# A change to a kernel

A Trainium2 kernel in Tile. Each change is traced through the code before it is run; then its result is given, and at the end why.

## The inputs

From the reference program:

~~~python
D_MODEL = 1024
BATCH = 1
SEQ = 2048
DEPTH = 1
CTX_LEN = 256
GRID_W = 64
W_CONV = D_MODEL
W_LRU = D_MODEL
LRU_BLOCKS = 8
LRU_BW = W_LRU // LRU_BLOCKS
CONV_A_WIDTH = 3
CONV_B_WIDTH = 4
LRU_C = 8.0
RMS_EPS = 1e-6
PROJ_WIDTHS = (W_CONV, W_CONV, W_CONV, W_CONV, W_LRU, W_LRU, D_MODEL, D_MODEL)
SPLIT_POINTS = tuple(int(v) for v in np.cumsum(PROJ_WIDTHS)[:-1])
D_IN = int(sum(PROJ_WIDTHS))
kernel_name = "hybrid_shortconv_rglru_dit_block"
_drawn_inputs = setup_inputs
def setup_inputs(seed: int = 0) -> dict:
    key = jax.random.key(seed)
    ks = jax.random.split(key, 20)
    f32 = jnp.float32
    nrm = lambda k, shape, s: jax.random.normal(k, shape, f32) * s
    x = nrm(ks[0], (BATCH, SEQ, D_MODEL), 1.0)
    c = nrm(ks[1], (BATCH, D_MODEL), 1.0)
    ctx = nrm(ks[2], (BATCH, CTX_LEN, D_MODEL), 1.0)
    c_ctx = nrm(ks[3], (D_MODEL,), 1.0)
    w_ada = nrm(ks[4], (DEPTH, D_MODEL, 3 * D_MODEL), D_MODEL ** -0.5)
    b_ada = nrm(ks[5], (DEPTH, 3 * D_MODEL), 0.02)
    norm_g = 1.0 + nrm(ks[6], (DEPTH, D_MODEL), 0.05)
    w_in = nrm(ks[7], (DEPTH, D_MODEL, D_IN), D_MODEL ** -0.5)
    conv3_w = nrm(ks[8], (DEPTH, CONV_A_WIDTH, W_CONV), CONV_A_WIDTH ** -0.5)
    conv4_w = nrm(ks[9], (DEPTH, CONV_B_WIDTH, W_LRU), CONV_B_WIDTH ** -0.5)
    conv4_b = nrm(ks[10], (DEPTH, W_LRU), 0.02)
    lru_wr = nrm(ks[11], (DEPTH, 2, LRU_BLOCKS, LRU_BW, LRU_BW), LRU_BW ** -0.5)
    lru_br = nrm(ks[12], (DEPTH, 2, W_LRU), 0.02)
    lru_wi = nrm(ks[13], (DEPTH, 2, LRU_BLOCKS, LRU_BW, LRU_BW), LRU_BW ** -0.5)
    lru_bi = nrm(ks[14], (DEPTH, 2, W_LRU), 0.02)
    a_pow = jax.random.uniform(ks[15], (DEPTH, 2, W_LRU), f32, 0.9, 0.999)
    base = a_pow ** (1.0 / LRU_C)
    lru_lambda = jnp.log(base) - jnp.log1p(-base)
    w_out_a = nrm(ks[16], (DEPTH, W_CONV, D_MODEL), W_CONV ** -0.5)
    w_out_b = nrm(ks[17], (DEPTH, W_LRU, D_MODEL), W_LRU ** -0.5)
    w_o = nrm(ks[18], (DEPTH, D_MODEL, D_MODEL), D_MODEL ** -0.5)
    final_g = 1.0 + nrm(ks[19], (D_MODEL,), 0.05)
    return {"x": x, "c": c, "ctx": ctx, "c_ctx": c_ctx, "w_ada": w_ada, "b_ada": b_ada,
            "norm_g": norm_g, "w_in": w_in, "conv3_w": conv3_w, "conv4_w": conv4_w,
            "conv4_b": conv4_b, "lru_wr": lru_wr, "lru_br": lru_br, "lru_wi": lru_wi,
            "lru_bi": lru_bi, "lru_lambda": lru_lambda, "w_out_a": w_out_a,
            "w_out_b": w_out_b, "w_o": w_o, "final_g": final_g}
def setup_inputs(seed=0):
    import zlib
    import numpy as np
    out = dict(_drawn_inputs(seed))
    spreads = {}
    factors = {'ctx': 10.762, 'lru_br': 26.868, 'lru_bi': 8.0}
    for name, (base, spread) in spreads.items():
        noise = np.random.default_rng([zlib.crc32(name.encode()), seed]).standard_normal(out[name].shape)
        drawn = base * np.exp(spread * noise) if base else spread * noise
        out[name] = __import__('jax').numpy.asarray(drawn.astype(out[name].dtype))
    for name, factor in factors.items():
        out[name] = (out[name] * factor).astype(out[name].dtype)
    return out
~~~

## The kernel

This version passes the check below. Lines that stand in the diff are not repeated here, as marked.

~~~python
from contextlib import ExitStack
import concourse.bass as bass
import concourse.tile as tile
from concourse import mybir
from concourse._compat import with_exitstack
F32 = mybir.dt.float32
F32R = mybir.dt.float32r
AF = mybir.ActivationFunctionType
ALU = mybir.AluOpType
PSUM = bass.MemoryType.PSUM
P = 128
D = 1024
K = D // P
SEQ = 2048
CTX = 256
T = 512
NT = SEQ // T
ROW = 64
EPS = 1e-6
PARAMS = (("g", K), ("bada", 3 * K), ("w3", 3 * K), ("w4", 4 * K), ("b4", K), ("br", 2 * K),
# ... lines 21 to 27 stand in the diff
    def load(dst, src):
        nc.sync.dma_start(out=dst, in_=src)
    def stt(o, a, s, b, op0, op1, **kw):
        dve.scalar_tensor_tensor(o, a, s, b, op0=op0, op1=op1, **kw)
    M, AD, SU = ALU.mult, ALU.add, ALU.subtract
    ps = ctx.enter_context(tc.tile_pool(name="ps", bufs=6, space=PSUM))
    bd = ctx.enter_context(tc.tile_pool(name="bd", bufs=2, space=PSUM))
    cst = ctx.enter_context(tc.tile_pool(name="cst", bufs=1))
    big = ctx.enter_context(tc.tile_pool(name="big", bufs=4))
    wp = ctx.enter_context(tc.tile_pool(name="wp", bufs=2))
    def acc(name):
        return ps.tile([P, T], F32, tag="acc", name=name)
    h_dram = tc.dram_tile([2, P, K, T], F32, name="h_dram")
    pk_dram = tc.dram_tile([K, 2, P, 3, T], F32, name="pk_dram")
    yl_dram = tc.dram_tile([K, NT, P, T], F32, name="yl_dram")
    pa_dram = tc.dram_tile([K, NT, P, T], F32, name="pa_dram")
# ... lines 44 to 49 stand in the diff
        o += n
    def col(nme, j):
        return pv[nme][:, j:j + 1]
    ones = cst.tile([P, P], F32, name="ones")
    dve.memset(ones, 1.0)
    epsd = cst.tile([P, 1], F32, name="epsd")
    dve.memset(epsd, EPS)
    sc = cst.tile([P, K, 2], F32, name="sc")
    A(sc[:, :, 0], pv["c"], AF.Sigmoid)
    A(sc[:, :, 1], pv["cc"], AF.Sigmoid)
    dve.tensor_mul(sc[:, :, 0], sc[:, :, 0], pv["c"])
    dve.tensor_mul(sc[:, :, 1], sc[:, :, 1], pv["cc"])
    ns = cst.tile([P, 2 * K], F32, name="ns")
    hs = cst.tile([P, 2 * K], F32, name="hs")
# ... lines 64 to 87 stand in the diff
            order += [win[4 * K + c], win[2 * K + c], win[c], win[K + c], win[3 * K + c]]
        order += [win[6 * K + d] for d in range(K)]
        order += [woa[d] for d in range(K)]
    for hf in range(2):
        order += [win[5 * K + c] for c in range(K)]
# ... lines 93 to 100 stand in the diff
        for a, b in ((wh, xh), (wl, xh), (wh, xl)):
# ... lines 102 to 125 stand in the diff
    def bcast_sum(src):
        a = acc("ss")
        n = src.shape[-1]
        pe.matmul(a[:, :n], ones, src, start=True, stop=True)
        return a[:, :n]
    def pq(tag, name, dt=F32R):
# ... lines 132 to 158 stand in the diff
        q = s0.tile([P, 2 * K], F32, name="q")
        stt(t0, lam, -1.0, lam, M, ALU.max)
        A(t0, t0, AF.Exp, scale=-1.0)
        dve.tensor_scalar(q, t0, 2.0, None, op0=AD)
        dve.reciprocal(q, q)
        dve.tensor_mul(q, q, t0)
        dve.tensor_mul(t0, q, q)
        dve.memset(t1, 1.0 / 19)
        for j in range(17, 0, -2):
            dve.tensor_mul(t1, t1, t0)
            dve.tensor_scalar(t1, t1, 1.0 / j, None, op0=AD)
        dve.tensor_mul(t1, t1, q)
        dve.tensor_scalar(q, lam, -1.0, 0.0, op0=M, op1=ALU.max)
# ... lines 172 to 323 stand in the diff
                        dve.tensor_copy(st[:, c, 0:1], pk[:, 2, T - 1:T])
                        if half == 1:
                            for tt in (1, 0):
                                pk = S[tt]
                                init = st[:, c, 1:2] if tt else S[1][:, 1, 0:1]
                                scan(pk[:, 1, ::-1], pk[:, 0, ::-1], pk[:, 1, ::-1], init)
# ... lines 330 to 512 stand in the diff
    import concourse.tile as _tile
    from concourse import mybir as _mybir
    from concourse.bass_utils import run_bass_kernel_spmd as _run
    g = {k: _np.asarray(v) for k, v in inputs.items()}
    def cols(v):
        return v.reshape(-1, P).T
    def blocks(w):
        return w.reshape(K, P, -1, P).transpose(2, 1, 0, 3)
    par = _np.concatenate([cols(v) for v in (
# ... lines 522 to 531 stand in the diff
        "wgate": wa[:, 2 * D:].T.reshape(K, P, D),
        "crow": g["c"].reshape(1, D),
        "win": blocks(g["w_in"][0]),
        "woa": blocks(g["w_out_a"][0]),
        "wob": blocks(g["w_out_b"][0]),
        "wo": blocks(g["w_o"][0]),
        "lru": lw.transpose(2, 3, 0, 1, 4).reshape(K, P, 4, P),
    }
    feed = {k: _np.ascontiguousarray(v) for k, v in feed.items()}
    nc = _bacc.Bacc("TRN2", target_bir_lowering=False, num_devices=1)
    args = [nc.dram_tensor(k, v.shape, _mybir.dt.from_np(v.dtype), kind="ExternalInput").ap()
            for k, v in feed.items()]
    o = nc.dram_tensor("outT", (K, P, SEQ), F32, kind="ExternalOutput").ap()
    with _tile.TileContext(nc) as tc:
        trunk(tc, *args, o)
    r = _run(nc, [feed], core_ids=[0])
    y = r.results[0]["outT"]
    return _np.ascontiguousarray(y.reshape(D, SEQ).T).reshape(1, SEQ, D)
~~~

## The check

Each version is built for the chip and then run in the instruction-level simulator with its race detector on. The run must end, and the outputs must be finite and agree with the reference within bounds. A version can fail by a data race, a semaphore race, a deadlock, NaN or inf, wrong values, a read of memory that it has not written, or a refusal by the build. The simulator fills memory that was never written with NaN and refuses most reads of bytes that still belong to an earlier tile. Tile gives a tile its slot at its first write; tiles of one tag take their slots in the order in which the code first writes them, while other ready work may be reordered; a deadlock over slots is found when the kernel is built.

## Change 1, to the kernel above

~~~diff
--- before.py
+++ after.py
@@ -21,7 +21,7 @@
           ("bi", 2 * K), ("lam", 2 * K), ("fg", K), ("c", K), ("cc", K))
 NPAR = sum(n for _, n in PARAMS)
 @with_exitstack
-def trunk(ctx: ExitStack, tc: tile.TileContext, par, xT, ctxT, wada, wgate, crow, win, woa, wob, wo, lru, out):
+def trunk(ctx: ExitStack, tc: tile.TileContext, par, eye2, xT, ctxT, wada, wgate, crow, win, woa, wob, wo, lru, out):
     nc = tc.nc
     act, dve, pe = nc.scalar, nc.vector, nc.tensor
     A = act.activation
@@ -44,6 +44,8 @@
     ctx.enter_context(tc.manual_schedule())
     pr = cst.tile([P, NPAR], F32, name="pr")
     load(pr, par)
+    eye = cst.tile([2, 2], F32, name="eye")
+    load(eye, eye2)
     pv, o = {}, 0
     for nme, n in PARAMS:
         pv[nme] = pr[:, o:o + n]
@@ -64,24 +66,6 @@
     st = cst.tile([P, K, 2], F32, name="st")
     ab = cst.tile([P, 2, 2, K], F32, name="ab")
     gate = cst.tile([P, K], F32, name="gate")
-    class Stream:
-        def __init__(self, srcs):
-            self.srcs, self.raw, self.hl = srcs, {}, {}
-        def fetch(self, i):
-            if i < len(self.srcs) and i not in self.raw:
-                r = wp.tile([P, K, P], F32, tag="wr", name=f"wr{i}")
-                load(r, self.srcs[i])
-                self.raw[i] = r
-        def split(self, i):
-            if i >= len(self.srcs):
-                return
-            self.fetch(i)
-            hi = wp.tile([P, K, P], F32R, tag="wh", name=f"wh{i}")
-            lo = wp.tile([P, K, P], F32R, tag="wl", name=f"wl{i}")
-            A(hi, self.raw[i], AF.Copy)
-            dve.tensor_sub(lo, self.raw[i], hi)
-            self.hl[i] = (hi, lo)
-            self.fetch(i + 1)
     order = []
     for hf in range(2):
         for c in range(K):
@@ -93,8 +77,24 @@
         order += [win[7 * K + d] for d in range(K)]
         order += [wob[d] for d in range(K)]
         order += [wo[d] for d in range(K)]
-    ws = Stream(order)
-    pos = [0]
+    raws, parts, special = {}, {}, {}
+    def fetch(i):
+        if i < len(order) and i not in raws:
+            raws[i] = wp.tile([P, K, P], F32, tag="wr", name=f"wr{i}")
+            load(raws[i], order[i])
+    def split(i):
+        if i >= len(order):
+            return
+        fetch(i)
+        if i in special:
+            hi, lo = special[i]()
+        else:
+            hi = wp.tile([P, K, P], F32R, tag="wh", name=f"wh{i}")
+            lo = wp.tile([P, K, P], F32R, tag="wl", name=f"wl{i}")
+        A(hi, raws[i], AF.Copy)
+        dve.tensor_sub(lo, raws[i], hi)
+        parts[i] = (hi, lo)
+        fetch(i + 1)
     def gemm(dst, w, x):
         (wh, wl), (xh, xl) = w, x
         n = 0
@@ -102,24 +102,13 @@
             for k in range(K):
                 pe.matmul(dst, a[:, k, :], b[:, k, :], start=n == 0, stop=n == 3 * K - 1)
                 n += 1
-    def block(x, after, mid=None, pre=None):
-        i = pos[0]
-        pos[0] += 1
-        w = ws.hl.pop(i)
-        if pre:
-            pre(ws.raw[i])
-        for t in range(2):
-            a = acc(f"a{i}_{t}")
-            gemm(a, w, x[t])
-            if t == 0:
-                ws.split(i + 1)
-            if mid:
-                mid(t)
-            after(t, a)
-        ws.raw.pop(i)
+    def unit(i, t, x):
+        a = acc(f"a{i}_{t}")
+        gemm(a, parts[i], x[t])
+        return a
     def rsq(dst, ss, tmp):
-        A(dst, ss, AF.Sqrt, bias=epsd, scale=1.0 / D)
-        dve.reciprocal(dst, dst)
+        A(dst, ss, AF.Ln, bias=epsd, scale=1.0 / D)
+        A(dst, dst, AF.Exp, scale=-0.5)
         stt(tmp, dst, -0.5 / D, dst, M, M)
         stt(tmp, ss, D * EPS, tmp, AD, M)
         stt(dst, tmp, 1.5, dst, AD, M)
@@ -132,27 +121,35 @@
         return big.tile([P, K, T], dt, tag=tag, name=name)
     def pair(tag, name):
         return [(pq(tag, f"{name}{t}h"), pq(tag, f"{name}{t}l")) for t in range(2)]
-    def mod(x, k, v=0):
-        dve.tensor_scalar(x, x, ab[:, v, 0, k:k + 1], ab[:, v, 1, k:k + 1], op0=M, op1=AD)
+    lag = []
+    def flush():
+        while lag:
+            lag.pop(0)()
     def put(dst, k, x):
-        A(dst[0][:, k, :], x, AF.Copy)
-        dve.tensor_sub(dst[1][:, k, :], x, dst[0][:, k, :])
+        hi, lo = dst[0][:, k, :], dst[1][:, k, :]
+        A(hi, x, AF.Copy)
+        lag.append(lambda: dve.tensor_sub(lo, x, hi))
+    def put_h(dst, k, x):
+        hi, lo = dst[0][:, k, :], dst[1][:, k, :]
+        b = ab[:, 0, 1, k:k + 1]
+        A(hi, x, AF.Identity, bias=b)
+        lag.append(lambda: stt(lo, x, b, hi, AD, SU))
+    def mod(x, rs, k, v=0):
+        stt(x, x, ab[:, v, 0, k:k + 1], rs, M, M)
     hT = pair("P", "hA")
     cxs = ExitStack()
     cx = cxs.enter_context(tc.tile_pool(name="cx", bufs=1))
     with tc.tile_pool(name="s0", bufs=1) as s0:
         xs = [pq("Q", f"xs{t}", F32) for t in range(2)]
-        load(xs[0], xT[0])
+        hc = cx.tile([P, K, CTX], F32, name="hc")
         wcs = {}
         def wload(m):
-            wcs[m] = s0.tile([P, K, 2, 2 * P], F32, tag="wc", name=f"wc{m}", bufs=2)
+            wcs[m] = s0.tile([P, K, 4 * P], F32, tag="wc", name=f"wc{m}", bufs=2)
             load(wcs[m], wada[m])
         wload(0)
         wload(1)
-        hc = cx.tile([P, K, CTX], F32, name="hc")
+        load(xs[0], xT[0])
         load(hc, ctxT)
-        load(xs[1], xT[1])
-        ws.fetch(0)
         lam = pv["lam"]
         t0 = s0.tile([P, 2 * K], F32, name="t0")
         t1 = s0.tile([P, 2 * K], F32, name="t1")
@@ -172,152 +169,179 @@
         stt(t1, t1, 2.0, q, M, AD)
         dve.tensor_scalar(ns, t1, -8.0, None, op0=M)
         dve.tensor_scalar(hs, t1, 4.0, None, op0=M)
-        sq = s0.tile([P, T], F32, name="sq")
-        tm = s0.tile([P, T], F32, name="tm")
-        def norm(x, n, name):
-            s = s0.tile([P, T], F32, tag="ssum", name=f"ssum{name}", bufs=2)[:, :n]
+        rss = {}
+        def sums(x, n, key):
+            s = rss[key] = s0.tile([P, n], F32, name=f"rs{key}")
             A(s, x[:, 0, :], AF.Square)
             for k in range(1, K):
-                A(sq[:, :n], x[:, k, :], AF.Square)
-                dve.tensor_add(s, s, sq[:, :n])
-            rsq(s, bcast_sum(s), tm[:, :n])
+                sq = s0.tile([P, T], F32, tag="sq", name="sq", bufs=2)[:, :n]
+                A(sq, x[:, k, :], AF.Square)
+                dve.tensor_add(s, s, sq)
+        def rs_of(key, n):
+            rsq(rss[key], bcast_sum(rss[key]), s0.tile([P, T], F32, tag="sq", name="tm", bufs=2)[:, :n])
+        mods = acc("mods")
+        mv = mods[:, :32].rearrange("p (m a j v) -> p m a j v", m=4, a=2, j=2)
+        rows = {}
+        def matvec(m):
+            r = acc(f"row{m}")[:2, :]
             for k in range(K):
-                dve.tensor_mul(x[:, k, :], x[:, k, :], s)
-        norm(xs[0], T, 0)
-        mods = acc("mods")
-        mv = mods[:, :4 * 2 * 2 * 2].rearrange("p (m a j v) -> p m a j v", m=4, a=2, j=2)
-        for m in range(4):
-            if m >= 2:
-                wload(m)
+                pe.matmul(r, sc[:, k, :], wcs[m][:, k, :], start=k == 0, stop=k == K - 1)
+            rows[m] = s0.tile([2, 4 * P], F32, tag="rows", name=f"rows{m}", bufs=2)
+            A(rows[m], r, AF.Copy)
+        def turn(m):
             for a in range(2):
                 for j in range(2):
-                    for k in range(K):
-                        pe.matmul(mv[:, m, a, j, :], wcs[m][:, k, a, j * P:(j + 1) * P], sc[:, k, :],
-                                  start=k == 0, stop=k == K - 1)
-        norm(hc, CTX, 2)
-        norm(xs[1], T, 1)
-        for v in range(2):
-            for j in range(2):
-                s_, b_ = ab[:, v, 0, j::2], ab[:, v, 1, j::2]
-                dve.tensor_add(s_, mv[:, :, 0, j, v], pv["bada"][:, K + j:2 * K:2])
-                stt(s_, s_, 1.0, pv["g"][:, j::2], AD, M)
-                dve.tensor_add(b_, mv[:, :, 1, j, v], pv["bada"][:, j:K:2])
-        ws.split(0)
+                    q_ = (2 * a + j) * P
+                    pe.matmul(mv[:, m, a, j, :], rows[m][:, q_:q_ + P], eye, start=True, stop=True)
+            k = 2 * m
+            for v in range(2):
+                s_, b_ = ab[:, v, 0, k:k + 2], ab[:, v, 1, k:k + 2]
+                dve.tensor_add(s_, mv[:, m, 0, :, v], pv["bada"][:, K + k:K + k + 2])
+                dve.tensor_add(b_, mv[:, m, 1, :, v], pv["bada"][:, k:k + 2])
+                stt(s_, s_, 1.0, pv["g"][:, k:k + 2], AD, M)
+        def hbuild(t, m):
+            for k in (2 * m, 2 * m + 1):
+                mod(xs[t][:, k, :], rss[t], k)
+                put_h(hT[t], k, xs[t][:, k, :])
+        matvec(0)
+        matvec(1)
+        wload(2)
+        wload(3)
+        fetch(0)
+        load(xs[1], xT[1])
+        fetch(1)
+        sums(xs[0], T, 0)
+        rs_of(0, T)
+        turn(0)
+        hbuild(0, 0)
+        sums(hc, CTX, 2)
+        rs_of(2, CTX)
+        matvec(2)
+        turn(1)
+        hbuild(0, 1)
+        matvec(3)
+        turn(2)
+        hbuild(0, 2)
+        split(0)
+        turn(3)
+        hbuild(0, 3)
+        flush()
+        load(h_dram[0], xs[0])
+        sums(xs[1], T, 1)
+        first = [unit(0, 0, hT)]
+        split(1)
+        first.append(unit(1, 0, hT))
+        rs_of(1, T)
+        for m in range(4):
+            hbuild(1, m)
+        flush()
+        load(h_dram[1], xs[1])
         for k in range(K):
-            mod(hc[:, k, :], k, 1)
-        for t in range(2):
-            for k in range(K):
-                mod(xs[t][:, k, :], k)
-                put(hT[t], k, xs[t][:, k, :])
-            load(h_dram[t], xs[t])
+            mod(hc[:, k, :], rss[2], k, 1)
+            dve.tensor_scalar(hc[:, k, :], hc[:, k, :], ab[:, 1, 1, k:k + 1], None, op0=AD)
     for half in range(2):
+        base = half * 7 * K
         ya = pair("Q", f"ya{half}")
         with tc.tile_pool(name=f"lp{half}", bufs=1) as lp:
             def lt(tag, bufs=1, shape=(P, T), dt=F32):
                 return lp.tile(list(shape), dt, tag=tag, name=tag, bufs=bufs)
-            for c in range(K):
-                wr = lt("br", 1, (P, 4, P))
-                load(wr, lru[c])
-                bh = lt("bh", 1, (P, 4, P), F32R)
-                bl = lt("bl", 1, (P, 4, P), F32R)
-                A(bh, wr, AF.Copy)
-                dve.tensor_sub(bl, wr, bh)
+            def scan(o, a, u, init):
+                dve.tensor_tensor_scan(o, a, u, init, op0=M, op1=AD)
+            wrs = {}
+            def bd_fetch(c):
+                if c < K:
+                    wrs[c] = lt("br", 1, (P, 4, P))
+                    load(wrs[c], lru[c])
+            bd_fetch(0)
+            def step(c):
                 S = {}
-                def conv4(a, xc, n, r):
+                i0 = base + 5 * c
+                def bd_split():
+                    S["bw"] = lt("bh", 1, (P, 4, P), F32R), lt("bl", 1, (P, 4, P), F32R)
+                    A(S["bw"][0], wrs[c], AF.Copy)
+                    dve.tensor_sub(S["bw"][1], wrs[c], S["bw"][0])
+                    bd_fetch(c + 1)
+                def conv4(a, xc, r):
                     A(xc, a, AF.Identity, scale=col("w4", 2 * K + c), bias=col("b4", c))
                     av = a.rearrange("p (g r) -> p g r", r=r)
                     xv = xc.rearrange("p (g r) -> p g r", r=r)
                     stt(xv[:, :, 2:], av[:, :, :r - 2], col("w4", c), xv[:, :, 2:], M, AD)
                     stt(xv[:, :, 1:], av[:, :, :r - 1], col("w4", K + c), xv[:, :, 1:], M, AD)
                     stt(xv[:, :, :r - 1], av[:, :, 1:], col("w4", 3 * K + c), xv[:, :, :r - 1], M, AD)
-                def split_x(xc, n):
-                    xh, xl = lt("xh", 1, dt=F32R), lt("xl", 1, dt=F32R)
-                    A(xh[:, :n], xc, AF.Copy)
-                    dve.tensor_sub(xl[:, :n], xc, xh[:, :n])
-                    return xh[:, :n], xl[:, :n]
-                def bdmm(dst, g, x):
-                    for n, (w, v) in enumerate(((bh, x[0]), (bl, x[0]), (bh, x[1]))):
-                        pe.matmul(dst, w[:, g, :], v, start=n == 0, stop=n == 2)
-                def gates(t, d, g, n=T):
-                    r, i, a = S[t, d]
-                    for j, (dst, b) in enumerate(((r, "br"), (i, "bi"))):
-                        A(dst, g[j], AF.Sigmoid, bias=col(b, d * K + c))
-                def decay(t, dirs=(0, 1)):
-                    for d in dirs:
-                        r, i, a = S[t, d]
-                        A(a, r, AF.Exp, scale=ns[:, d * K + c:d * K + c + 1])
-                        A(r, r, AF.Tanh, scale=hs[:, d * K + c:d * K + c + 1])
-                    for d in dirs:
-                        A(S[t, d][0], S[t, d][0], AF.Sqrt)
-                def drive(t, xc):
-                    for d in range(2):
-                        r, i, a = S[t, d]
-                        dve.tensor_mul(i, i, xc)
-                        stt(r, a, 1.0, r, AD, M)
-                        dve.tensor_mul(i, i, r)
+                def split_x(xc):
+                    n = xc.shape[-1]
+                    xh, xl = lt("xh", 1, dt=F32R)[:, :n], lt("xl", 1, dt=F32R)[:, :n]
+                    A(xh, xc, AF.Copy)
+                    dve.tensor_sub(xl, xc, xh)
+                    S["x"] = (xh, xl)
                 def alloc_gates(t, n=T):
                     pk = lt("pk", 2, (P, 3, T))
                     S[t, 0] = [lt(x)[:, :n] for x in ("rf", "if", "af")]
                     S[t, 1] = [lt("rb")[:, :n], pk[:, 1, :n], pk[:, 0, :n]]
                     S[t] = pk
-                def scan(o, a, u, init):
-                    dve.tensor_tensor_scan(o, a, u, init, op0=M, op1=AD)
-                def bdpair(t, d, x, n=T):
-                    g = []
+                def bdmm(t, d, n=T):
+                    (bh, bl), (xh, xl) = S["bw"], S["x"]
+                    S["g"] = g = []
+                    p_ = bd.tile([P, T], F32, tag="bd", name="bdp") if n < T else None
                     for j in range(2):
-                        p_ = bd.tile([P, T], F32, tag="bd", name="bdp")[:, :n]
-                        bdmm(p_, 2 * d + j, x)
-                        g.append(p_)
-                    gates(t, d, g, n)
-                if half == 0:
-                    def pre(raw):
-                        a = acc("ac")[:, :CTX]
-                        for k in range(K):
-                            pe.matmul(a, raw[:, k, :], hc[:, k, :], start=k == 0, stop=k == K - 1)
-                        xc = lt("xc", 2)[:, :CTX]
-                        conv4(a, xc, CTX, CTX)
-                        S["cx"] = (xc, split_x(xc, CTX))
-                else:
-                    pre = None
-                def mid_l(t):
-                    if half == 0 and t == 0:
-                        xc, x = S["cx"]
-                        alloc_gates("c", CTX)
-                        for d in range(2):
-                            bdpair("c", d, x, CTX)
-                        decay("c")
-                        drive("c", xc)
-                        pk = S["c"]
-                        r, i, a = S["c", 0]
-                        scan(pk[:, 2, :CTX], a, i, 0.0)
-                        dve.tensor_copy(st[:, c, 0:1], pk[:, 2, CTX - 1:CTX])
-                        r, i, a = S["c", 1]
-                        scan(i[:, ::-1], a[:, ::-1], i[:, ::-1], 0.0)
-                        dve.tensor_copy(st[:, c, 1:2], i[:, 0:1])
-                def aft_l(t, a):
-                    xc = lt("xc", 2)
-                    conv4(a, xc, T, ROW)
-                    S["xc", t] = xc
-                    if t == 0:
-                        S["x"] = split_x(xc, T)
-                block(hT, aft_l, mid_l, pre)
-                def mid_g(t):
-                    if t == 0:
-                        alloc_gates(0)
-                    bdpair(0, t, S["x"])
-                    if t == 1:
-                        S["x"] = split_x(S["xc", 1], T)
-                        decay(0)
-                def aft_g(t, a):
+                        if n < T:
+                            q_ = p_[:, j * n:(j + 1) * n]
+                        else:
+                            q_ = bd.tile([P, T], F32, tag="bd", name="bdp")
+                        for m, (w, v) in enumerate(((bh, xh), (bl, xh), (bh, xl))):
+                            pe.matmul(q_, w[:, 2 * d + j, :], v, start=m == 0, stop=m == 2)
+                        g.append(q_)
+                def sig(t, d):
+                    for q_, dst, b in zip(S["g"], S[t, d], ("br", "bi")):
+                        A(dst, q_, AF.Sigmoid, bias=col(b, d * K + c))
+                def decay(t):
+                    for d in range(2):
+                        r, i, a = S[t, d]
+                        A(a, r, AF.Exp, scale=ns[:, d * K + c:d * K + c + 1])
+                        A(r, r, AF.Tanh, scale=hs[:, d * K + c:d * K + c + 1])
+                    for d in range(2):
+                        A(S[t, d][0], S[t, d][0], AF.Sqrt)
+                def drive(t, xc, d):
+                    r, i, a = S[t, d]
+                    dve.tensor_mul(i, i, xc)
+                    stt(r, a, 1.0, r, AD, M)
+                    dve.tensor_mul(i, i, r)
+                def cx_gemm():
+                    a = acc("ac")[:, :CTX]
+                    for k in range(K):
+                        pe.matmul(a, raws[i0][:, k, :], hc[:, k, :], start=k == 0, stop=k == K - 1)
+                    S["xcc"] = lt("xc", 2)[:, :CTX]
+                    conv4(a, S["xcc"], CTX)
+                    split_x(S["xcc"])
+                def cx_bd():
+                    alloc_gates("c", CTX)
+                    for d in range(2):
+                        bdmm("c", d, CTX)
+                        sig("c", d)
+                def cx_scan():
+                    decay("c")
+                    pk = S["c"]
+                    drive("c", S["xcc"], 0)
+                    r, i, a = S["c", 0]
+                    scan(pk[:, 2, :CTX], a, i, 0.0)
+                    dve.tensor_copy(st[:, c, 0:1], pk[:, 2, CTX - 1:CTX])
+                    drive("c", S["xcc"], 1)
+                    r, i, a = S["c", 1]
+                    scan(i[:, ::-1], a[:, ::-1], i[:, ::-1], 0.0)
+                    dve.tensor_copy(st[:, c, 1:2], i[:, 0:1])
+                def conv_x(t, a):
+                    S["xc", t] = lt("xc", 2)
+                    conv4(a, S["xc", t], ROW)
+                def gc(t, a):
                     S["gc", t] = lt("gc", 2)
                     A(S["gc", t], a, AF.Copy)
-                block(hT, aft_g, mid_g)
-                def finish(t):
+                def scans(t):
                     pk = S[t]
-                    drive(t, S["xc", t])
+                    drive(t, S["xc", t], 0)
                     r, i, a = S[t, 0]
                     init = st[:, c, 0:1] if t == 0 else S[0][:, 2, T - 1:T]
                     scan(pk[:, 2, :], a, i, init)
+                    drive(t, S["xc", t], 1)
                     if half == 0:
                         load(pk_dram[c, t], pk)
                     if t == 1:
@@ -330,183 +354,340 @@
                                 dve.tensor_add(pk[:, 2, :], pk[:, 2, :], pk[:, 1, :])
                                 load(yl_dram[c, 2 + tt], pk[:, 2, :])
                             dve.tensor_copy(st[:, c, 1:2], S[0][:, 1, 0:1])
-                def conv3(t):
+                def conv3(t, a):
                     cv = S["gc", t]
-                    y = lt("cn", 2)
+                    dve.tensor_mul(cv, a, cv)
+                    y = S["y", t] = lt("cn", 2)
                     dve.tensor_scalar(y, cv, col("w3", K + c), None, op0=M)
                     cv_, yv = (z.rearrange("p (g r) -> p g r", r=ROW) for z in (cv, y))
                     stt(yv[:, :, 1:], cv_[:, :, :ROW - 1], col("w3", c), yv[:, :, 1:], M, AD)
                     stt(yv[:, :, :ROW - 1], cv_[:, :, 1:], col("w3", 2 * K + c), yv[:, :, :ROW - 1], M, AD)
-                    S["y", t] = y
-                def mid_v(t):
-                    if t == 0:
-                        alloc_gates(1)
-                    bdpair(1, t, S["x"])
-                def aft_v(t, a):
-                    dve.tensor_mul(S["gc", t], a, S["gc", t])
-                    conv3(t)
-                    if t == 0:
-                        finish(0)
-                    else:
-                        decay(1)
-                block(hT, aft_v, mid_v)
-                def aft_b(t, a):
+                def gb(t, a):
                     dve.tensor_mul(S["y", t], S["y", t], a)
-                    if t == 0:
-                        finish(1)
-                block(hT, aft_b)
-                def aft_z(t, a):
+                def za(t, a):
                     sg = lt("sg", 2)
                     A(sg, a, AF.Sigmoid)
                     dve.tensor_mul(sg, sg, a)
                     dve.tensor_mul(S["y", t], S["y", t], sg)
+                    flush()
                     put(ya[t], c, S["y", t])
-                block(hT, aft_z)
+                if half == 0 and c == 0:
+                    bd_split()
+                    conv_x(0, first[0])
+                    gc(0, first[1])
+                    cx_gemm()
+                    a = unit(i0, 1, hT)
+                    split(i0 + 2)
+                    cx_bd()
+                    cx_scan()
+                    conv_x(1, a)
+                    a = unit(i0 + 1, 1, hT)
+                    split(i0 + 3)
+                    gc(1, a)
+                    split_x(S["xc", 0])
+                    alloc_gates(0)
+                    a = unit(i0 + 2, 0, hT)
+                    bdmm(0, 0)
+                    sig(0, 0)
+                    bdmm(0, 1)
+                    sig(0, 1)
+                    decay(0)
+                    split_x(S["xc", 1])
+                    conv3(0, a)
+                    scans(0)
+                else:
+                    if half == 0:
+                        cx_gemm()
+                    a = unit(i0, 0, hT)
+                    bd_split()
+                    if half == 0:
+                        cx_bd()
+                    conv_x(0, a)
+                    if half == 0:
+                        cx_scan()
+                    split_x(S["xc", 0])
+                    flush()
+                    a = unit(i0, 1, hT)
+                    split(i0 + 2)
+                    conv_x(1, a)
+                    a = unit(i0 + 1, 0, hT)
+                    gc(0, a)
+                    alloc_gates(0)
+                    bdmm(0, 0)
+                    sig(0, 0)
+                    a = unit(i0 + 1, 1, hT)
+                    bdmm(0, 1)
+                    split(i0 + 3)
+                    gc(1, a)
+                    sig(0, 1)
+                    split_x(S["xc", 1])
+                    decay(0)
+                    a = unit(i0 + 2, 0, hT)
+                    conv3(0, a)
+                    scans(0)
+                a = unit(i0 + 2, 1, hT)
+                alloc_gates(1)
+                bdmm(1, 0)
+                split(i0 + 4)
+                sig(1, 0)
+                conv3(1, a)
+                a = unit(i0 + 3, 0, hT)
+                bdmm(1, 1)
+                sig(1, 1)
+                decay(1)
+                gb(0, a)
+                a = unit(i0 + 3, 1, hT)
+                split(i0 + 5)
+                gb(1, a)
+                scans(1)
+                a = unit(i0 + 4, 0, hT)
+                za(0, a)
+                a = unit(i0 + 4, 1, hT)
+                split(i0 + 6)
+                za(1, a)
+            for c in range(K):
+                step(c)
+            flush()
         if half == 0:
             cxs.close()
         with tc.tile_pool(name=f"op{half}", bufs=1) as op:
-            sgs = {}
-            rst = {}
-            def aft_m(d):
-                def f(t, a):
-                    if half == 0:
-                        n = 2 * d + t
-                        tt, k = 2 + n // K, n % K
-                        xp = op.tile([P, T], F32, tag="xp", name="xp", bufs=3)
-                        load(xp, xT[tt, :, k, :])
-                        if k == 0:
-                            rst[tt] = op.tile([P, T], F32, tag=f"ss{tt}", name=f"ss{tt}")
-                            A(rst[tt], xp, AF.Square)
+            sgs, rst, xps = {}, {}, {}
+            def xfetch(n):
+                if half == 0 and n < 16:
+                    xps[n] = op.tile([P, 2, T], F32, tag="xp", name=f"xp{n}", bufs=3)
+                    load(xps[n], xT[2 + n % 8 // 4, :, 2 * (n % 4):2 * (n % 4) + 2, :])
+            xfetch(0)
+            xfetch(1)
+            i0 = base + 5 * K
+            for n in range(2 * K):
+                d, t = n // 2, n % 2
+                a = unit(i0 + d, t, hT)
+                if t:
+                    split(i0 + d + 2)
+                s = sgs[d, t] = op.tile([P, T], F32, tag="sm", name="sm", bufs=16)
+                A(s, a, AF.Sigmoid)
+                if half == 0 and n < 8:
+                    tt, x = 2 + n // 4, xps.pop(n)
+                    if n % 4 == 0:
+                        rst[tt] = op.tile([P, T], F32, tag=f"ss{tt}", name=f"ss{tt}")
+                    for j in range(2):
+                        if n % 4 == 0 and j == 0:
+                            A(rst[tt], x[:, 0, :], AF.Square)
                         else:
-                            A(xp, xp, AF.Square)
-                            dve.tensor_add(rst[tt], rst[tt], xp)
-                    s = op.tile([P, T], F32, tag="sm", name="sm", bufs=16)
-                    A(s, a, AF.Sigmoid)
-                    sgs[d, t] = s
-                return f
-            for d in range(K):
-                block(hT, aft_m(d))
+                            A(x[:, j, :], x[:, j, :], AF.Square)
+                            dve.tensor_add(rst[tt], rst[tt], x[:, j, :])
+                    xfetch(n + 2)
+                if half == 0 and n in (8, 10):
+                    tt = 2 + (n - 8) // 2
+                    rsq(rst[tt], bcast_sum(rst[tt]), op.tile([P, T], F32, tag="tm", name="tm2"))
             if half == 0:
                 hN = pair("P", "hB")
-                tm2 = op.tile([P, T], F32, tag="xp", name="tm2", bufs=3)
-                for tt in (2, 3):
-                    rsq(rst[tt], bcast_sum(rst[tt]), tm2)
-            def aft_o(d):
-                def f(t, a):
-                    s = sgs[d, t]
-                    dve.tensor_mul(s, s, a)
-                    load(pa_dram[d, 2 * half + t], s)
-                    if half == 0:
-                        n = 2 * d + t
-                        tt, k = n // K, n % K
-                        xp = op.tile([P, T], F32, tag="xp", name="xp2", bufs=3)
-                        load(xp, xT[2 + tt, :, k, :])
-                        dve.tensor_mul(xp, xp, rst[2 + tt])
-                        mod(xp, k)
-                        put(hN[tt], k, xp)
-                return f
-            for d in range(K):
-                block(ya, aft_o(d))
+            i0 = base + 6 * K
+            for n in range(2 * K):
+                d, t = n // 2, n % 2
+                a = unit(i0 + d, t, ya)
+                if t:
+                    split(i0 + d + 2)
+                s = sgs[d, t]
+                dve.tensor_mul(s, s, a)
+                load(pa_dram[d, 2 * half + t], s)
+                if half == 0 and n < 8:
+                    x, tt = xps.pop(8 + n), n // 4
+                    for j in range(2):
+                        k = 2 * (n % 4) + j
+                        mod(x[:, j, :], rst[2 + tt], k)
+                        put_h(hN[tt], k, x[:, j, :])
+                    flush()
+                    xfetch(n + 10)
         if half == 0:
             hT = hN
+    bp = ctx.enter_context(tc.tile_pool(name="bp", bufs=1))
+    tail = []
+    def w4(name):
+        return bp.tile([P, 2, T], F32, tag="w4", name=name, bufs=8)
+    def tmp(name):
+        return bp.tile([P, T], F32, tag="tp", name=name, bufs=7)
+    LAST = ((1, 0, T), (0, 0, T // 2), (0, T // 2, T // 2))
+    lds, ldq = [], []
     for half in (1, 0):
-        with tc.tile_pool(name=f"bp{half}", bufs=1) as bp:
-            yb = pair("Q" if half else "P", f"yb{half}")
-            def w4(name):
-                return bp.tile([P, 2, T], F32, tag="w4", name=name, bufs=8)
-            def ld(src, d):
-                x = bp.tile([P, 2, T], F32, tag="ld", name="ld", bufs=2)
-                load(x, src)
-                return x
-            def tmp(name):
-                return bp.tile([P, T], F32, tag="tp", name=name, bufs=4)
-            def halfsrc(dr, d):
-                return dr[d, 2 * half:2 * half + 2].rearrange("t p n -> p t n")
+        h2 = slice(2 * half, 2 * half + 2)
+        lds += [yl_dram[d, h2].rearrange("t p n -> p t n") for d in range(K)]
+        lds += [pa_dram[d, h2].rearrange("t p n -> p t n") for d in range(K)]
+        if half == 1:
+            lds += [xT[h2, :, d, :].rearrange("t p n -> p t n") for d in range(K)]
+        else:
+            lds += [xT[t, :, 2 * j:2 * j + 2, n:n + m] for t, n, m in LAST for j in range(4)]
+    def ld_fetch():
+        if lds:
+            src = lds.pop(0)
+            x = bp.tile([P, 2, T], F32, tag="ld", name="ld", bufs=2)[:, :, :src.shape[-1]]
+            load(x, src)
+            ldq.append(x)
+    def ld():
+        x = ldq.pop(0)
+        ld_fetch()
+        return x
+    def norm_out(zt, ss, n, dsts):
+        rsq(ss, bcast_sum(ss), tmp("tm3")[:, :n])
+        out_jobs = []
+        for d in range(K):
+            def job(d=d):
+                z = zt(d)
+                stt(z, z, col("fg", d), ss, M, M)
+                if dsts(d):
+                    load(*dsts(d))
+            out_jobs.append(job)
+        return out_jobs
+    for half in (1, 0):
+        base = 14 * K + (1 - half) * 4 * K
+        yb = pair("Q" if half else "P", f"yb{half}")
+        if half == 1:
+            ld_fetch()
+            cb = w4("cb")
+            cv = cb.rearrange("p t n -> p (t n)")
+            sb = w4("sb")
+            sv = sb.rearrange("p t n -> p (t n)")
+            load(cv, crow.broadcast_to([P, D]))
+            A(sv, cv, AF.Sigmoid)
+            dve.tensor_mul(cv, cv, sv)
+        for c in range(K):
             if half == 1:
-                cb = w4("cb")
-                cv = cb.rearrange("p t n -> p (t n)")
-                sb = w4("sb")
-                sv = sb.rearrange("p t n -> p (t n)")
-                load(cv, crow.broadcast_to([P, D]))
-                A(sv, cv, AF.Sigmoid)
-                dve.tensor_mul(cv, cv, sv)
-            def aft_zb(c):
-                yl = ld(halfsrc(yl_dram, c), c)
-                if half == 1:
-                    wg = w4("wg").rearrange("p t n -> p (t n)")
-                    load(wg, wgate[c])
-                def f(t, a):
-                    s = tmp("sz")
-                    A(s, a, AF.Sigmoid)
-                    dve.tensor_mul(s, s, a)
-                    dve.tensor_mul(s, s, yl[:, t, :])
-                    put(yb[t], c, s)
-                    if half == 1 and t == 0:
-                        stt(wg, wg, 1.0, cv, M, M, accum_out=gate[:, c:c + 1])
-                return f
-            for c in range(K):
-                block(hT, aft_zb(c))
+                wg = w4("wg").rearrange("p t n -> p (t n)")
+                load(wg, wgate[c])
+            yl = ld()
+            for t in range(2):
+                a = unit(base + c, t, hT)
+                if t:
+                    split(base + c + 2)
+                flush()
+                s = tmp("sz")
+                A(s, a, AF.Sigmoid)
+                dve.tensor_mul(s, s, a)
+                dve.tensor_mul(s, s, yl[:, t, :])
+                put(yb[t], c, s)
+                if half == 1 and t == 0:
+                    stt(wg, wg, 1.0, cv, M, M, accum_out=gate[:, c:c + 1])
+                if tail:
+                    tail.pop(0)()
+        flush()
+        while tail:
+            tail.pop(0)()
+        if half == 1:
+            dve.tensor_add(gate, gate, pv["bada"][:, 2 * K:])
+        sgs, pks = {}, {}
+        def pk_fetch(n):
+            if half == 1 and n < 2 * K:
+                pks[n] = [tmp("pk") for _ in range(3)]
+                for j in range(3):
+                    load(pks[n][j], pk_dram[n // 2, 1 - n % 2, :, j, :])
+        pk_fetch(0)
+        i0 = base + K
+        for n in range(2 * K):
+            d, t = n // 2, n % 2
+            if t == 0:
+                sgs[d] = w4("smb")
+            a = unit(i0 + d, t, hT)
+            if t:
+                split(i0 + d + 2)
+            A(sgs[d][:, t, :], a, AF.Sigmoid)
             if half == 1:
-                dve.tensor_add(gate, gate, pv["bada"][:, 2 * K:])
-            sgs = {}
-            def aft_mb(d):
-                s = sgs[d] = w4("smb")
-                def f(t, a):
-                    A(s[:, t, :], a, AF.Sigmoid)
-                    if half == 1:
-                        pk = bp.tile([P, 3, T], F32, tag="pk", name="pkb", bufs=1)
-                        load(pk, pk_dram[d, 1 - t])
-                        init = st[:, d, 1:2]
-                        dve.tensor_tensor_scan(pk[:, 1, ::-1], pk[:, 0, ::-1], pk[:, 1, ::-1], init,
-                                               op0=M, op1=AD)
-                        dve.tensor_copy(st[:, d, 1:2], pk[:, 1, 0:1])
-                        dve.tensor_add(pk[:, 2, :], pk[:, 2, :], pk[:, 1, :])
-                        load(yl_dram[d, 1 - t], pk[:, 2, :])
-                return f
+                pk_fetch(n + 1)
+                ab_, ub, hf = pks.pop(n)
+                dve.tensor_tensor_scan(ub[:, ::-1], ab_[:, ::-1], ub[:, ::-1], st[:, d, 1:2], op0=M, op1=AD)
+                dve.tensor_copy(st[:, d, 1:2], ub[:, 0:1])
+                dve.tensor_add(hf, hf, ub)
+                load(yl_dram[d, 1 - t], hf)
+        mg = pair("P" if half else "Q", f"mg{half}")
+        i0 = base + 2 * K
+        for d in range(K):
+            pa = ld()
+            for t in range(2):
+                a = unit(i0 + d, t, yb)
+                if t:
+                    split(i0 + d + 2)
+                flush()
+                s = tmp("mgt")
+                dve.tensor_mul(s, sgs[d][:, t, :], a)
+                dve.tensor_add(s, s, pa[:, t, :])
+                put(mg[t], d, s)
+        flush()
+        i0 = base + 3 * K
+        zs = {}
+        if half == 1:
+            hT = pair("Q", "hC")
+            hxs = {}
+            def hx_fetch(n):
+                if n < 2 * K:
+                    hxs[n] = tmp("hx")
+                    load(hxs[n], h_dram[n // K, :, n % K, :])
+            ssq = [tmp(f"ssq{t}") for t in range(2)]
+            hx_fetch(0)
+            hx_fetch(1)
             for d in range(K):
-                block(hT, aft_mb(d))
-            mg = pair("P" if half else "Q", f"mg{half}")
-            def aft_ob(d):
-                pa = ld(halfsrc(pa_dram, d), d)
-                def f(t, a):
-                    s = tmp("mgt")
-                    dve.tensor_mul(s, sgs[d][:, t, :], a)
-                    dve.tensor_add(s, s, pa[:, t, :])
-                    put(mg[t], d, s)
-                return f
-            for d in range(K):
-                block(yb, aft_ob(d))
-            if half == 1:
-                hT = pair("Q", "hC")
-            zs = {}
-            sqp = bp.tile([P, 3, T], F32, tag="pk", name="sqp", bufs=1)
-            ssq = [sqp[:, t, :] for t in range(2)]
-            def aft_wo(d):
-                xt = ld(xT[2 * half:2 * half + 2, :, d, :].rearrange("t p n -> p t n"), d)
+                xt = ld()
                 z = zs[d] = w4("z")
-                def f(t, a):
+                for t in range(2):
+                    n = 2 * d + t
+                    a = unit(i0 + d, t, mg)
+                    if t:
+                        split(i0 + d + 2)
                     stt(z[:, t, :], a, gate[:, d:d + 1], xt[:, t, :], M, AD)
+                    flush()
+                    hx = hxs.pop(n)
+                    put_h(hT[n // K], n % K, hx)
+                    hx_fetch(n + 2)
                     if d == 0:
                         A(ssq[t], z[:, t, :], AF.Square)
                     else:
                         s = tmp("sqt")
                         A(s, z[:, t, :], AF.Square)
                         dve.tensor_add(ssq[t], ssq[t], s)
-                    if half == 1:
-                        n = 2 * d + t
-                        hx = tmp("hx")
-                        load(hx, h_dram[n // K, :, n % K, :])
-                        put(hT[n // K], n % K, hx)
-                return f
-            for d in range(K):
-                block(mg, aft_wo(d))
-            tm3 = tmp("tm3")
-            for t in range(2):
-                rsq(ssq[t], bcast_sum(ssq[t]), tm3)
-            for d in range(K):
-                for t in range(2):
-                    stt(zs[d][:, t, :], zs[d][:, t, :], col("fg", d), ssq[t], M, M)
-                load(out[d, :, 2 * half * T:(2 * half + 2) * T].rearrange("p (t n) -> p t n", t=2), zs[d])
+            flush()
+            def start(t, zs=zs, ssq=ssq):
+                tail.extend(norm_out(
+                    lambda d: zs[d][:, t, :], ssq[t], T,
+                    lambda d: (out[d, :, (2 + t) * T:(3 + t) * T], zs[d][:, t, :])))
+            tail.append(lambda: (start(0), start(1)))
+        else:
+            for j in range(K):
+                def dest(j=j):
+                    if "w" not in zs:
+                        zs["w"] = [pq("P", f"wo{n}") for n in range(4)]
+                    q_ = slice((j % 4) * P, (j % 4 + 1) * P)
+                    return [zs["w"][2 * h + j // 4][:, :, q_] for h in range(2)]
+                if j >= 2:
+                    special[i0 + j] = dest
+            for t, n0, n in LAST:
+                ss = tmp("ss")[:, :n]
+                sl = slice(n0, n0 + n)
+                for d in range(K):
+                    if d % 2 == 0:
+                        xt = ld()
+                        if n0 == 0:
+                            zs[t, d // 2] = w4("z")
+                    z = zs[t, d // 2][:, d % 2, sl]
+                    a = acc("ao")[:, :n]
+                    gemm(a, parts[i0 + d], [v[:, :, sl] for v in mg[t]])
+                    if t:
+                        split(i0 + d + 2)
+                    stt(z, a, gate[:, d:d + 1], xt[:, d % 2, :], M, AD)
+                    if d == 0:
+                        A(ss, z, AF.Square)
+                    else:
+                        s = tmp("sqt")[:, :n]
+                        A(s, z, AF.Square)
+                        dve.tensor_add(ss, ss, s)
+                    if tail:
+                        tail.pop(0)()
+                def begin(t=t, n0=n0, n=n, ss=ss, sl=sl):
+                    tail.extend(norm_out(
+                        lambda d: zs[t, d // 2][:, d % 2, sl], ss, n,
+                        lambda d: d % 2 and (
+                            out[d - 1:d + 1, :, t * T + n0:t * T + n0 + n].rearrange("d p n -> p d n"),
+                            zs[t, d // 2][:, :, sl])))
+                tail.append(begin)
+            while tail:
+                tail.pop(0)()
 def kernel(**inputs):
     import numpy as _np
     import concourse.bacc as _bacc
@@ -522,10 +703,11 @@
         g["norm_g"], g["b_ada"], g["conv3_w"], g["conv4_w"], g["conv4_b"], g["lru_br"], g["lru_bi"],
         g["lru_lambda"], g["final_g"], g["c"], g["c_ctx"])], axis=1)
     wa = g["w_ada"][0]
-    ss = wa[:, :2 * D].reshape(K, P, 2, 4, 2 * P)[:, :, ::-1].transpose(3, 1, 0, 2, 4)
+    ss = wa[:, :2 * D].reshape(K, P, 2, 4, 2 * P)[:, :, ::-1].transpose(3, 1, 0, 2, 4).reshape(4, P, K, 4 * P)
     lw = _np.stack([g["lru_wr"][0], g["lru_wi"][0]], axis=1)
     feed = {
         "par": par,
+        "eye2": _np.eye(2, dtype=_np.float32),
         "xT": g["x"][0].reshape(NT, T, K, P).transpose(0, 3, 2, 1),
         "ctxT": g["ctx"][0].reshape(CTX, K, P).transpose(2, 1, 0),
         "wada": ss,
~~~

### Trace

1. Hunks in order.
   - New input `eye2` and const tile `eye` [2,2].
   - `Stream`/`block` become `fetch`, `split`, `unit`, with tags wr/wh/wl at 2 slots each.
   - `rsq` uses Ln and Exp.
   - `put`/`put_h` defer the low part into `lag`. `mod` no longer adds the bias.
   - The prologue uses `matvec` rows and `turn` through the `mods` bank.
   - `step(c)` is reordered by hand, and the context gates share one `bd` bank.
   - The `op` pool fetches x in pairs.
   - One `bp` pool serves both back halves, with queues `lds` and `tail`, and `special` places for late weights.
   - The host reshapes `wada`.

2. Modulation layout. The host row is (m, p, k, a, 256) flattened to 512. `q_ = (2*a+j)*P` therefore picks a*256+j*128. `matvec` has lhsT [128,2] and rhs [128,512], so its output is [2,512], exactly one 2 KiB bank. `turn` has lhsT [2,128] and rhs `eye` [2,2], giving [128,2]. Columns k=2m and 2m+1 match `bada[:, K+k:K+k+2]`, and a=0 is the scale because of `[::-1]`. Each matmul in `mods` is a complete group, so a later `start` clears only the written bits, not the data (the Trainium skill, PSUM). Nothing accumulates there afterwards, and all values agree.

3. Bias. `mod` gives x*scale*rs. `put_h` forms hi=x+b and lo=(x+b)-hi. `h_dram` stores the version without bias, and the reload goes through `put_h`, which adds it once. `hc` gets its bias by the following `tensor_scalar`. In `rsq`, exp(-0.5 ln(ss/D+eps)) is the inverse root and the Newton lines are unchanged.

4. Does a lagged subtraction come too late? `flush()` precedes `unit(0,0,hT)`, and also step 0, whose `unit(i0,1,hT)` reads tile 1. `ya` is flushed after the c loop, `hN` per n, `yb` and `mg` after their loops, `hC` after wo. For y in tag cn, `za(1)` leaves one lag; the next step flushes it before its `conv3`. In wo, hx n stays live with hx n+1, hx n+2, two ssq and one sqt, which is 6 of 7 slots.

5. Weight slots, first trip. wh/wl hold 0 and 1. `split(2)` follows `unit(0,1)`, `split(3)` follows `unit(1,1)`, and `split(6)` follows `unit(4,1)`. The step ends with 5 and 6 split, as the next step needs. For c=7, i0+6 is base+41, the second gate weight. woa ends with base+56 and base+57. The last index is 175, and `split(176)` returns.

6. Raw slots: `split(1)` calls `fetch(2)`, but `cx_gemm` reads `raws[0]` later. Is that a cycle or stale data? The release of wr0 depends on every accessor, so wr0 holds its slot until `cx_gemm` has read it, and the load of wr2 waits for wr1's slot. On the SP queue the store of `h_dram[1]` and the load of `lru[0]` stand behind it. `cx_gemm` on PE needs `hc`, made by DVE from `rss[2]` and `ab`, and an acc slot; `mods` and the rows are done by then. On PE it follows `unit(1,0)` and the sum for `rs_of(1)`, whose inputs xs[1], wr0 and wr1 were loaded before wr2. The DVE writes of `hc` precede the `bd_split` subtraction that wants `lru[0]`. No edge leads back to the load, so the queues have no cycle.

7. The same for c=1: `split(6)` fetches wr7, which takes wr6's slot, and `cx_gemm` opens step 1 reading wr5. Before it on PE stands `unit(4,1)`, with parts[4] already split. Acc slots are freed by ACT and DVE work whose loads precede wr7. `lru[1]` was fetched in the earlier `bd_split`. There is again no path back. What `manual_schedule` does is not shown, though other ready work may be reordered.

8. Acc tiles: mods, row0, row1, ss0, ss2, row2 make six, and row3 is the seventh. mods lives on, but row0 was evacuated by `A(rows[m], r, ...)`, and slots come from a free pool.

9. Tags in `step`.
   - xc has 2 slots: xcc and xc0 are live until `cx_scan`, then xc1 follows.
   - xh/xl: each `split_x` follows the last `bdmm` of the previous content.
   - bd: two tiles per `bdmm`, evacuated by `sig` before the next. The context form puts two finished groups in one bank, and the second start leaves the first one's data.
   - rf/if/af/rb: `scans(0)` precedes `alloc_gates(1)`.

10. Space in bytes per partition. cst is 1664, big 131072 and wp 24576, together 157312.
    - With s0: cx 8192, wc 32768, sums 5120, sq 4096, rows 4096, small 192, for 211776.
    - With lp: 8192+47104, for 212608.
    - With op: 51200, for 208512.
    - With bp: w4 32768, tp 14336, ld 8192, for 212608.
    - The limit is about 212,800, so each fits, by about 200 at the tightest.

11. The `op` pool. xps n, n+1, n+2 fill 3 slots, and the flush precedes `xfetch(n+10)`. Indices 8 to 15 map to tiles 2 and 3 again, and `rsq` ran at n=8 and 10.

12. Back phase. `lds` runs one ahead. The first yl of half 0 is fetched at the last xT `ld()` of half 1, after all `yl_dram` stores. pk tiles use 3+3 of 7. The eight z tiles of half 1 stay live until `while tail` empties, before `smb`.

13. `special`: j=2..7 lie in four P tiles. yb of half 0, the earlier P owner, is last read in the ob loop, before `split(170)`. Weights 168 and 169 keep both wh/wl slots, since no more are taken. In the last passes, xT slices, `sl` and `ss` all have width 256. `begin` binds its values by defaults. Pairs are stored at odd d, after both jobs.

14. Every traced value and lifetime closes. The riskiest access is the late read of `raws[i0]` in `cx_gemm`, after the fetch of another raw tile. Deadlock at build remains the main alternative. The forecast is a pass.

Verdict before the run: it passes the check (chance of passing: 77 in 100).

### Result

The version passed the check.

## Why change 1 passed

A near version deadlocked:

~~~text
DeadlockException: Deadlock detected!
Tile xc_556 (needed by I-557, InstActivation from kernel.py::265) is waiting for a slot of tag 'xc' (without tag= or offset=, a tile's tag is its name) of pool 'lp0' (bufs=2); all of that tag's slots are held by xc_477, xc_493.
If the tiles on a line above must be live at the same time, raise bufs= for their tag or give some of them another tag.
  line 724, in kernel: with _tile.TileContext(nc) as tc:
~~~

From that version to this one:

~~~diff
--- before.py
+++ after.py
@@ -380,6 +380,6 @@
                     split(i0 + 2)
                     cx_bd()
+                    cx_scan()
                     conv_x(1, a)
-                    cx_scan()
                     a = unit(i0 + 1, 1, hT)
                     split(i0 + 3)
@@ -508,4 +508,5 @@
     def tmp(name):
         return bp.tile([P, T], F32, tag="tp", name=name, bufs=7)
+    LAST = ((1, 0, T), (0, 0, T // 2), (0, T // 2, T // 2))
     lds, ldq = [], []
     for half in (1, 0):
@@ -516,9 +517,10 @@
             lds += [xT[h2, :, d, :].rearrange("t p n -> p t n") for d in range(K)]
         else:
-            lds += [xT[t, :, 2 * j:2 * j + 2, :] for t in (1, 0) for j in range(4)]
+            lds += [xT[t, :, 2 * j:2 * j + 2, n:n + m] for t, n, m in LAST for j in range(4)]
     def ld_fetch():
         if lds:
-            x = bp.tile([P, 2, T], F32, tag="ld", name="ld", bufs=2)
-            load(x, lds.pop(0))
+            src = lds.pop(0)
+            x = bp.tile([P, 2, T], F32, tag="ld", name="ld", bufs=2)[:, :, :src.shape[-1]]
+            load(x, src)
             ldq.append(x)
     def ld():
@@ -656,17 +658,18 @@
                 if j >= 2:
                     special[i0 + j] = dest
-            for t, n0, n in ((1, 0, T), (0, 0, T // 2), (0, T // 2, T // 2)):
+            for t, n0, n in LAST:
                 ss = tmp("ss")[:, :n]
                 sl = slice(n0, n0 + n)
                 for d in range(K):
-                    if n0 == 0 and d % 2 == 0:
-                        zs[t, d // 2] = w4("z")
-                        zs["x", t, d // 2] = ld()
-                    z, xt = zs[t, d // 2][:, d % 2, sl], zs["x", t, d // 2][:, d % 2, sl]
+                    if d % 2 == 0:
+                        xt = ld()
+                        if n0 == 0:
+                            zs[t, d // 2] = w4("z")
+                    z = zs[t, d // 2][:, d % 2, sl]
                     a = acc("ao")[:, :n]
                     gemm(a, parts[i0 + d], [v[:, :, sl] for v in mg[t]])
                     if t:
                         split(i0 + d + 2)
-                    stt(z, a, gate[:, d:d + 1], xt, M, AD)
+                    stt(z, a, gate[:, d:d + 1], xt[:, d % 2, :], M, AD)
                     if d == 0:
                         A(ss, z, AF.Square)
~~~

The tightest place is tag `xc` in `step(0)`, allocated by `lt("xc", 2)`. Three tiles pass through two slots: `S["xc", 0]`, then `S["xcc"]`, then `S["xc", 1]`. The first stays needed until `scans(0)`. The second is last read by `drive("c", S["xcc"], 1)` inside `cx_scan()`. The order `cx_scan()` then `conv_x(1, a)` frees a slot before the third tile is written.

The near version had these two lines the other way round. Its message says that `xc_556`, needed by the InstActivation I-557, waits while `xc_477` and `xc_493` hold both slots. Likely that activation is the `A(xc, a, AF.Identity, ...)` of `conv_x(1, a)`. The activations of `decay("c")` stood behind it on ACT, whose written order `manual_schedule` keeps, and `drive` needs their results. The slot rule comes from the message.

The same diff closes a second shortage in tag `ld` (2 slots). The near version kept four x tiles from the pass `(0, 0, T // 2)` for the next pass. Now `lds` reloads each slice, and `xt` is finished after two values of `d`. The near version would likely have stopped there too (not run).

The late read of `raws[i0]` is harmless because that tile holds its slot until `cx_gemm` has read it, and the next raw tile takes the other slot, which the split just before it frees.

On a chip. No chip run of this version is shown, and a pass in the simulator leaves that open.

The trace in hindsight. Step 9 decided this risk, in one line and without the ACT order behind it. It is false in "xcc and xc0 are live until `cx_scan`": only xcc ends there, and xc0 is read until `scans(0)`, so exactly one slot is free for xc1.

Step 10 recounts correctly: 212608 bytes of about 212,800, about 200 left. Steps 12 and 13 follow `lds` and the slices of width 256, but do not count the two `ld` slots across the last passes, the second place where the near version differs.

Step 7 left unseen builder behaviour open. The pass shows that the raw load does not block `cx_gemm`. Step 14 ranked the late read of `raws[i0]` as riskiest, although the near run shows the `xc` order was at least as fragile.

To carry over. When a hand-scheduled kernel is reordered, count for each tag the tiles still to be read at every new first write, and check whether the reads that free a slot, or any work whose results they need, stand behind that write on an in-order engine. Do the same for tiles kept from one pass to the next.
